# A change to a kernel

A Trainium2 kernel in Tile. Each change is traced through the code before it is run; then its result is given, and at the end why.

## The inputs

From the reference program:

~~~python
D_MODEL = 1024
BATCH = 1
SEQ = 2048
DEPTH = 1
D_PLE = 256
GRID_W = 64
D_NA = D_MODEL // 2
NA_HEADS = 8
NA_HEAD_DIM = D_NA // NA_HEADS
NA_WIN_H = 8
NA_WIN_W = 16
NA_QBLOCK_W = 16
NA_KBLOCK_W = 32
NA_BIAS_H = 2 * NA_WIN_H - 1
NA_BIAS_W = 2 * NA_WIN_W - 1
D_ML = D_MODEL - D_NA
ML_HEADS = 4
ML_HEAD_DIM = D_ML // ML_HEADS
ML_CONV = 5
ML_CHUNK = 128
N_GATES = 4 * ML_HEADS
D_IN = 3 * D_NA + 4 * D_ML + N_GATES
D_MIX = D_NA + D_ML
N_GROUPS = 4
EXPERTS_PER_GROUP = 8
N_EXPERTS = N_GROUPS * EXPERTS_PER_GROUP
TOP_K = 2
D_EXPERT = 512
MOE_BLOCK = 128
EPS = 1e-6
NEG_INF = -1e30
kernel_name = 'hybrid_na2d_mlstm_hmoe_encoder'
_drawn_inputs = setup_inputs
def setup_inputs(seed: int = 0) -> dict:
    key = jax.random.key(seed)
    ks = jax.random.split(key, 26)
    f32 = jnp.float32
    def nrm(k, shape, scale):
        return jax.random.normal(k, shape, f32) * scale
    def gain(k, shape):
        return 1.0 + nrm(k, shape, 0.02)
    f_bias = jnp.linspace(3.0, 6.0, ML_HEADS, dtype=f32)
    b_gate = jnp.concatenate([
        nrm(ks[2], (DEPTH, ML_HEADS), 0.1),
        f_bias + nrm(ks[3], (DEPTH, ML_HEADS), 0.1),
        nrm(ks[4], (DEPTH, ML_HEADS), 0.1),
        f_bias + nrm(ks[5], (DEPTH, ML_HEADS), 0.1)], axis=-1)
    return {
        'x': nrm(ks[0], (BATCH, SEQ, D_MODEL), 1.0),
        'p': nrm(ks[1], (DEPTH, BATCH, SEQ, D_PLE), 1.0),
        'w_in': nrm(ks[6], (DEPTH, D_MODEL, D_IN), D_MODEL ** -0.5),
        'b_gate': b_gate,
        'conv_w': nrm(ks[7], (DEPTH, ML_CONV, 2 * D_ML), ML_CONV ** -0.5),
        'conv_b': nrm(ks[8], (DEPTH, 2 * D_ML), 0.02),
        'rpb': nrm(ks[9], (DEPTH, NA_HEADS, NA_BIAS_H, NA_BIAS_W), 0.1),
        'g_na': gain(ks[10], (DEPTH, D_NA)),
        'g_ml': gain(ks[11], (DEPTH, D_ML)),
        'w_out': nrm(ks[12], (DEPTH, D_MIX, D_MODEL), D_MIX ** -0.5),
        'g_mix': gain(ks[13], (DEPTH, D_MODEL)),
        'g_moe': gain(ks[14], (DEPTH, D_MODEL)),
        'w_route_group': nrm(ks[15], (DEPTH, D_MODEL, N_GROUPS), D_MODEL ** -0.5),
        'b_route_group': nrm(ks[16], (DEPTH, N_GROUPS), 0.01),
        'w_route_expert': nrm(ks[17], (DEPTH, D_MODEL, N_EXPERTS), D_MODEL ** -0.5),
        'b_route_expert': nrm(ks[18], (DEPTH, N_EXPERTS), 0.01),
        'w_exp_gate': nrm(ks[19], (DEPTH, N_EXPERTS, D_MODEL, D_EXPERT), D_MODEL ** -0.5),
        'w_exp_up': nrm(ks[20], (DEPTH, N_EXPERTS, D_MODEL, D_EXPERT), D_MODEL ** -0.5),
        'w_exp_down': nrm(ks[21], (DEPTH, N_EXPERTS, D_EXPERT, D_MODEL), D_EXPERT ** -0.5),
        'g_ple': gain(ks[22], (DEPTH, D_MODEL)),
        'w_ple': nrm(ks[23], (DEPTH, D_PLE, D_MODEL), D_PLE ** -0.5),
        'w_ple_gate': nrm(ks[24], (DEPTH, D_MODEL, D_MODEL), D_MODEL ** -0.5),
        'g_final': gain(ks[25], (D_MODEL,)),
    }
def setup_inputs(seed=0):
    import zlib
    import numpy as np
    out = dict(_drawn_inputs(seed))
    spreads = {}
    factors = {'conv_b': 5.146,
     'g_na': 8.677,
     'g_ml': 16.028,
     'b_route_group': 29.642,
     'b_route_expert': 15.853,
     'g_ple': 64.0,
     'g_final': 7.855,
     'g_moe': 4.965}
    for name, (base, spread) in spreads.items():
        noise = np.random.default_rng([zlib.crc32(name.encode()), seed]).standard_normal(out[name].shape)
        drawn = base * np.exp(spread * noise) if base else spread * noise
        out[name] = jnp.asarray(drawn.astype(out[name].dtype))
    for name, factor in factors.items():
        out[name] = (out[name] * factor).astype(out[name].dtype)
    return out
~~~

## The kernel

This version passes the check below. Parts that the changes do not touch are left out, as marked.

~~~python
import math
from contextlib import ExitStack
import concourse.bass as bass
import concourse.tile as tile
from concourse import mybir
from concourse._compat import with_exitstack
F32 = mybir.dt.float32
R32 = mybir.dt.float32r
BF16 = mybir.dt.bfloat16
I32 = mybir.dt.int32
AF = mybir.ActivationFunctionType
OP = mybir.AluOpType
# ... lines 13 to 15 left out
S = 2048
D = 1024
# ... lines 18 to 20 left out
def bcast_rows(ap, n, parts=128, off=0):
    return bass.AP(tensor=ap.tensor, offset=ap.offset + off, ap=[[0, parts], [1, n]])
# ... lines 23 to 29 left out
):
# ... lines 31 to 34 left out
    dpool = ctx.enter_context(tc.tile_pool(name="scratch", bufs=1, space=DRAM))
    cpool = ctx.enter_context(tc.tile_pool(name="consts", bufs=1))
# ... lines 37 to 41 left out
    vm_s = dpool.tile([S, 512], F32, name="vm_s")
# ... lines 43 to 56 left out
    def tok(c):
        return slice(c * 128, c * 128 + 128)
    def rsqrt(pool, ss, n, w):
# ... lines 60 to 67 left out
        for _ in range(3):
# ... lines 69 to 80 left out
    def split(hi, lo, src, sc=1.0):
        nc.scalar.activation(hi, src, AF.Copy, scale=sc)
        if isinstance(sc, float) and sc == 1.0:
            nc.vector.tensor_tensor(lo, src, hi.bitcast(F32), op=OP.subtract)
        else:
            nc.vector.scalar_tensor_tensor(lo, src, sc, hi.bitcast(F32), op0=OP.mult, op1=OP.subtract)
    def sb(stack, name, bufs, side=None):
        return stack.enter_context(tc.tile_pool(name=name, bufs=bufs, side=side, reuse_waits="tile"))
    def psb(stack, name, bufs, side=None):
        return stack.enter_context(tc.tile_pool(name=name, bufs=bufs, space=PSUM, side=side, reuse_waits="tile"))
# ... lines 91 to 95 left out
    kn_s = dpool.tile([S, 512], F32, name="kn_s")
    cb_s = dpool.tile([16, 128, 516], F32, name="cb_s")
# ... lines 98 to 100 left out
    KC0 = (0, 8, 24, 32)
    CT = (0, 1, 1, 2)
    RB = ((0, 0, 12, 0), (8, 4, 16, -4), (16, 12, 16, -4), (24, 20, 12, -4))
    u_c = cpool.tile([128, 8, 16], F32, name="u_c")
# ... lines 105 to 111 stand in the diff
        j2 = gp.tile([128, 128], I32, name="j2", tag="g_b")
        nc.gpsimd.iota(j2, pattern=[[1, 128]], base=-127, channel_multiplier=1)
        nc.vector.tensor_scalar(rev, j2, 0.0, None, op0=OP.is_equal)
        nc.vector.memset(ones, 1.0)
        def T(nm, tag=None):
            return gp.tile([128, 128], F32, name=nm, tag=tag or nm)
        def P(shape):
            return gps.tile(shape, F32, name="gps", tag="mm")
# ... lines 120 to 127 left out
        yield
# ... lines 129 to 132 left out
        nc.scalar.activation(e, e, AF.Exp, scale=-1.0)
# ... lines 134 to 152 left out
        yield
        yield
        yield
# ... lines 156 to 182 left out
        nc.scalar.activation(gd, gd, AF.Exp, scale=-1.0)
        dg = T("g_dg", "lf")
        nc.vector.tensor_scalar(dg, ident, wi[:, 127:128], None, op0=OP.mult)
        yield
        yield
        ps = P([128, 128])
        nc.tensor.matmul(ps, ones, dg, start=True, stop=True)
        nc.vector.tensor_copy(dcb.rearrange("p g c -> p (g c)"), ps)
# ... lines 191 to 196 left out
        for src, dst in ((u, u_c), (ws, ws_c), (gd, gd_c)):
            t = turned(src)
            yield
# ... lines 200 to 204 left out
        for src, dst in ((nm, nm_s), (wi, wi_s)):
            t = turned(src)
            yield
# ... lines 208 to 211 left out
    def na_phase(wk, psc):
        v_r = v_s.rearrange("(r c) d -> r c d", c=64)
        qhs, kls = [], []
        for i in range(2):
# ... lines 216 to 223 stand in the diff
        def prep(u):
            pr, hg, h, j = units[u]
            K0 = 12 * pr
            if h % 8 == 0 and j == 0:
                for i in range(2):
                    nc.gpsimd.dma_start(kls[i][64:128, :], na_bad[pr])
            if h % 4 == 0 and j == 0:
                vL = []
                for rg in range(5):
# ... lines 233 to 246 stand in the diff
                ksl = slice(K0 * 64, K0 * 64 + 1280)
                kh = kh_s[h, :, ksl]
                nc.gpsimd.dma_start(kd, bass.AP(tensor=kh.tensor, offset=kh.offset,
                                                ap=[[0, 2], [S, 64], [1, 1280]]))
                nc.gpsimd.dma_start(kl[0:64, :], kl_s[h, :, ksl])
                bt = wk.tile([128, 528], F32, name="bt")
                nc.sync.dma_start(bt, bass.AP(tensor=rp_s.tensor, offset=rp_s.offset + h * 128 * RW + 255,
                                              ap=[[RW, 128], [1, 528]]))
                cur["k"] = kd, kl, bt
            r0 = RB[pr * 2 + j][0]
            qt = wk.tile([128, 512], R32, name="qt")
# ... lines 258 to 260 left out
            mn = wk.tile([128, 4], F32, name="mn", bufs=3)
            sm = wk.tile([128, 4], F32, name="sm", bufs=3)
            return cur["k"] + (cur["v"], cur["o"][j], qt, qh, mn, sm)
        def score(u, cb, t):
            pr, hg, h, j = units[u]
            kd, kl, bt, vL, o_all, qt, qh, mn, sm = t
# ... lines 267 to 276 left out
            pt = wk.tile([128, 512], F32, name="pt", tag="pt", bufs=3)
# ... lines 278 to 280 left out
            nc.scalar.activation(pt[:, :n], pt[:, :n], AF.Exp, bias=mn[:, cb:cb + 1], scale=-1.0,
                                 accum_out=sm[:, cb:cb + 1])
            return pt
        def turn_p(u, cb, pt):
            pr, hg, h, j = units[u]
# ... lines 286 to 289 left out
            pT = wk.tile([128, 4, 128], F32, name="pT")
# ... lines 291 to 295 left out
        def weigh_v(u, cb, pT, t, po):
            pr, hg, h, j = units[u]
            kd, kl, bt, vL, o_all, qt, qh, mn, sm = t
# ... lines 299 to 302 left out
            for c in range(nch):
                nc.tensor.matmul(po[:, cb, :], pT[:, c, :], vL[rl // 4 + c][cb][:, hc:hc + 64],
                                 start=(c == 0), stop=(c == nch - 1))
            if cb == 3:
                rs = wk.tile([128, 4, 1], F32, name="rs")
                nc.vector.reciprocal(rs[:, :, 0], sm)
                nc.vector.tensor_tensor(o_all[:, :, hc:hc + 64], po, rs.to_broadcast([128, 4, 64]), op=OP.mult)
                if h % 4 == 3:
                    finish(o_all, r0, hg)
        def steps():
# ... lines 313 to 315 left out
            for i in range(n + 2):
# ... lines 317 to 321 left out
                yield
                if 1 <= i <= n:
                    u, cb = divmod(i - 1, 4)
                    Q[i - 1] = turn_p(u, cb, P.pop(i - 1))
                if 2 <= i:
# ... lines 327 to 329 left out
                    weigh_v(u, cb, Q.pop(i - 2), T[u], O[u])
                    if cb == 3:
                        del T[u], O[u]
        def finish(o_all, r0, hg):
            ss = wk.tile([128, 4, 4], F32, name="ss_o")
            for cp in range(2):
                sq = wk.tile([128, 8, 64], F32, name="sq_o", tag="pt", bufs=3)
                nc.scalar.activation(sq.rearrange("p a b -> p (a b)"),
                                     o_all[:, cp * 2:cp * 2 + 2, :].rearrange("p a b -> p (a b)"), AF.Square)
                nc.vector.tensor_reduce(ss[:, cp * 2:cp * 2 + 2, :].rearrange("p a b -> p (a b)"), sq,
                                        axis=AX.X, op=OP.add)
            r = rsqrt(wk, ss.rearrange("p a b -> p (a b)"), 64, 16)
# ... lines 342 to 353 stand in the diff
            pass
    def pull(g, n=1):
        for _ in range(n):
            if next(g, self_) is self_:
                return False
        return True
    self_ = object()
    wo = ExitStack()
    na = ExitStack()
    with ExitStack() as ph:
        apool = sb(ph, "a_act", 2)
        epool = sb(ph, "a_ev", 2)
        pmm = psb(ph, "a_mm", 3)
        gml = epool.tile([128, 512], F32, name="gml", bufs=1)
        cw = epool.tile([128, CONV, 8], F32, name="cw", bufs=1)
        cb_ = epool.tile([128, 8], F32, name="cb_", bufs=1)
        tail = epool.tile([128, 8, 4], F32, name="tail", bufs=1)
        wpools = []
        def load_w(c0, w, sc=1.0):
            wpool = wpools[-1]
            pieces = []
            for k0 in range(0, 8, 2):
                raw = wpool.tile([128, 2, w], F32, name="w_raw", tag="w_raw", bufs=3)
                nc.sync.dma_start(raw, w_in[k0 * 128:(k0 + 2) * 128, c0:c0 + w].rearrange("(k p) c -> p k c", p=128))
                hi = wpool.tile([128, 2, w], R32, name="w_hi", tag="w_hi")
                lo = wpool.tile([128, 2, w], R32, name="w_lo", tag="w_lo")
                split(hi, lo, raw, sc)
                pieces.append((hi, lo))
            return pieces
        aT = {}
        def norm_tile(xpool, ptp, b, t):
            if t == 0:
                aT[b] = tuple(apool.tile([128, 8, 512], R32, name=n_, tag=n_) for n_ in ("a_hi", "a_lo"))
            hi, lo = aT[b]
            r0 = b * 512 + t * 128
            xt = xpool.tile([128, D], F32, name="xt", bufs=3)
            nc.sync.dma_start(xt, x[r0:r0 + 128, :])
            xn = xpool.tile([128, D], F32, name="xn")
            if r0 == 0:
                nc.sync.dma_start(gm, bcast_rows(g_mix, D))
            r = rms_scale(xpool, xt, D, xn)
            nc.vector.scalar_tensor_tensor(xn, xt, r, gm, op0=OP.mult, op1=OP.mult)
            for k0 in (0, 4):
                tp = ptp.tile([128, 4, 128], F32, name="tp")
                for k in range(4):
                    nc.tensor.transpose(tp[:, k, :], xn[:, (k0 + k) * 128:(k0 + k + 1) * 128], ident)
                split(hi[:, k0:k0 + 4, t * 128:(t + 1) * 128], lo[:, k0:k0 + 4, t * 128:(t + 1) * 128], tp)
        def norm_block(xpool, ptp, b):
            for t in range(4):
                norm_tile(xpool, ptp, b, t)
        def group(ps, pairs):
            n = len(pairs)
            cols, c = 0, ps.shape[1]
            for i, (l_, r_) in enumerate(pairs):
                nc.tensor.matmul(ps, l_, r_, start=(i == 0), stop=(i == n - 1))
                cols += c
                if cols >= FILL and i < n - 1:
                    cols = 0
                    yield
        def col_group(W, ct, b):
            hi, lo = aT[b]
            ps = pmm.tile([128, 512], F32, name="mm")
            sl = slice(ct * 128, ct * 128 + 128)
            pairs = []
            for k in range(8):
                wh, wl = (w_[:, k % 2, sl] for w_ in W[k // 2])
                pairs += [(wh, hi[:, k, :]), (wh, lo[:, k, :]), (wl, hi[:, k, :])]
            yield from group(ps, pairs)
            return ps
        def row_group(W, w, b, t):
            hi, lo = aT[b]
            ps = pmm.tile([128, 512], F32, name="mm")
            sl = slice(t * 128, t * 128 + 128)
            pairs = []
            for k in range(8):
                wh, wl = (w_[:, k % 2, :w] for w_ in W[k // 2])
                pairs += [(hi[:, k, sl], wh), (hi[:, k, sl], wl), (lo[:, k, sl], wh)]
            yield from group(ps[:, :w], pairs)
            return ps
        def do_qk(W, u, b, pool, is_k):
            for ct in range(2):
                h0 = u * 4 + ct * 2
                ps = yield from col_group(W, ct, b)
                eh = pool.tile([128, 512], R32, name="eh")
                el = pool.tile([128, 512], R32, name="el")
                if is_k:
                    split(eh, el, ps)
                else:
                    perm = "p (c i j) -> p i c j"
                    split(eh.rearrange(perm, c=4, i=8), el.rearrange(perm, c=4, i=8),
# ... lines 444 to 450 left out
                yield
        def do_v(W, u, b, ts=range(4)):
            for t in ts:
                ps = yield from row_group(W, 256, b, t)
                ev = epool.tile([128, 512], F32, name="ev")
                nc.scalar.activation(ev[:, :256], ps[:, :256], AF.Copy)
# ... lines 457 to 465 stand in the diff
                nv = max(0, min(512 - c0, 260))
                no = max(0, min(1024 - c0, 260)) - nv
                if nv:
                    nc.scalar.activation(ev[:, :nv], ps[:, :nv], AF.Copy)
                    nc.scalar.dma_start(vm_s[tok(tt), c0:c0 + nv], ev[:, :nv])
                if no:
                    oc = c0 + nv - 512
                    eo = ev[:, nv:nv + no]
                    nc.scalar.activation(eo, ps[:, nv:nv + no], AF.Tanh, scale=0.5)
                    nc.vector.scalar_tensor_tensor(eo, eo, 1.0, gml[:, oc:oc + no], op0=OP.add, op1=OP.mult)
                    nc.gpsimd.dma_start(so_s[tok(tt), oc:oc + no], eo)
                if u == 3:
                    gp = ps[:, 244:260].rearrange("p (d i h) -> p d i h", d=2, i=2)
                    bv = bg.rearrange("p (d i h) -> p d i h", d=2, i=2)
                    for d, cc in ((0, tt), (1, 15 - tt)):
                        nc.vector.tensor_tensor(g_i[:, d, :, cc], gp[:, d, 0, :], bv[:, d, 0, :], op=OP.add)
                        nc.vector.tensor_tensor(g_f[:, d, :, cc], gp[:, d, 1, :], bv[:, d, 1, :], op=OP.add)
                yield
        held = []
        def natural_k(left=0):
            while len(held) > left:
                h, t0, n, acc = held.pop(0)
                for j0 in (0, 512):
                    m = min(n - j0, 512)
                    if m <= 0:
                        continue
                    full, rest = divmod(m, 128)
                    tp = pmm.tile([128, 4, 128], F32, name="mm")
                    kt = epool.tile([128, 4, 128], F32, name="ev")
                    for j in range(0, m, 128):
                        w = min(128, m - j)
                        nc.tensor.transpose(tp[0:w, j // 128, :], acc[:, j0 + j:j0 + j + w], ident)
                    hs = slice(h * 128, h * 128 + 128)
                    r0 = t0 + j0
                    if full:
                        nc.scalar.activation(kt[:, :full, :], tp[:, :full, :], AF.Copy)
                        nc.scalar.dma_start(kn_s[r0:r0 + full * 128, hs].rearrange("(j p) e -> p j e", p=128),
                                            kt[:, :full, :])
                    if rest:
                        nc.scalar.activation(kt[0:rest, full, :], tp[0:rest, full, :], AF.Copy)
                        nc.scalar.dma_start(kn_s[r0 + full * 128:r0 + m, hs], kt[0:rest, full, :])
        def do_mqk(W, u, b):
            for ct in range(2):
                c = u * 2 + ct
                z = epool.tile([128, 520], F32, name="z")
                o0 = 2 if b == 0 else 4
                if b == 0:
                    nc.vector.memset(z[:, 0:2], 0.0)
                else:
                    nc.vector.tensor_copy(z[:, 0:4], tail[:, c, :])
# ... lines 516 to 528 stand in the diff
                                                   op0=OP.mult, op1=OP.add)
                nc.scalar.activation(z[:, :n], acc[:, :n], AF.Tanh)
                if c < 4:
                    nc.vector.tensor_scalar(z[:, :n], z[:, :n], 1.0, 128.0 ** -0.5, op0=OP.add, op1=OP.mult)
                    nc.vector.tensor_tensor(acc[:, :n], acc[:, :n], z[:, :n], op=OP.mult)
                else:
                    nc.vector.scalar_tensor_tensor(acc[:, :n], z[:, :n], 1.0, acc[:, :n], op0=OP.add, op1=OP.mult)
                nc.gpsimd.dma_start(qk_s[c * 128:c * 128 + 128, t0:t0 + n], acc[:, :n])
                if c >= 4:
# ... lines 538 to 544 stand in the diff
            def unit(kind, u):
                if kind == "q":
                    return load_w(u * 256, 256, 0.125), lambda W, b: do_qk(W, u, b, xpool, False)
                if kind == "k":
                    return load_w(512 + u * 256, 256), lambda W, b: do_qk(W, u, b, xpool, True)
                if kind == "v":
                    return load_w(1024 + u * 256, 256), lambda W, b: do_v(W, u, b)
                if kind == "g":
                    return load_w(2560 + u * 260, 260), lambda W, b: do_vog(W, u, b)
                return load_w(1536 + u * 256, 256), lambda W, b: do_mqk(W, u, b)
            def run(units, blocks):
                us = [unit(*u) for u in units]
                for b in blocks:
                    for W, f in us:
                        drain(f(W, b))
            def late(units, blocks):
                us = [unit(*units[0])]
                for i in range(len(units)):
                    if i + 1 < len(units):
                        us.append(unit(*units[i + 1]))
                    W, f = us[i]
# ... lines 566 to 572 stand in the diff
                for u in range(2):
                    drain(do_v(Wv[u], u, 0, (t,)))
            Wq = unit("q", 0)
            norm_block(xpool, ptp, 1)
            drain(Wq[1](Wq[0], 0))
# ... lines 578 to 583 stand in the diff
            nc.sync.dma_start(cb_, conv_b[0].rearrange("(c p) -> p c", p=128))
            for t_ in (gml, cw, cb_):
                nc.vector.tensor_scalar(t_, t_, 0.5, None, op0=OP.mult)
            rt = xpool.tile([8, 26, 32], F32, name="xt", bufs=3)
            nc.vector.memset(rt, 0.0)
            nc.sync.dma_start(rt[:, 5:20, 0:31], rpb[0])
            for i in range(8):
                nc.sync.dma_start(bass.AP(tensor=rp_s.tensor, offset=rp_s.offset + i * (16 * RW + 32),
                                          ap=[[128 * RW, 8], [RW + 1, 16], [1, 832]]),
# ... lines 593 to 619 stand in the diff
    w2 = cpool.tile([128, 16], F32, name="w2")
    lcs = ExitStack()
    lc = sb(lcs, "l_c", 1)
    with ExitStack() as ph:
        lw = sb(ph, "l_w", 2)
        pqk = psb(ph, "l_qk", 1)
        pst = psb(ph, "l_st", 2)
        io = lc.tile([128, 128], F32, name="io")
# ... lines 628 to 633 stand in the diff
            nc.vector.tensor_scalar(m[:, 0, :], ji, 0.0, NEG, op0=op, op1=OP.mult)
            mk.append(m.to_broadcast([128, 4, 128]))
        gmo = lc.tile([128, D], F32, name="gmo")
        nc.sync.dma_start(gmo, bcast_rows(g_moe, D))
# ... lines 638 to 681 stand in the diff
            kT = lw.tile([128, 4, 128], F32, name="kT")
            nc.sync.dma_start(kT, qv[:, 4:8, tok(c)])
            qk = pqk.tile([128, 4, 128], F32, name="qk")
            for h in range(4):
                nc.tensor.matmul(qk[:, h, :], kT[:, h, :], qT[:, h, :], start=True, stop=True)
            out_ = []
            for d in range(2):
                cc = c if d == 0 else 15 - c
                bc = lw.tile([128, 4, 128], F32, name="bc")
                nc.sync.dma_start(bc, bass.AP(tensor=nm_s.tensor, offset=nm_s.offset + (d * 64 + cc) * 128,
                                              ap=[[0, 128], [2048, 4], [1, 128]]))
                qw = lw.tile([128, 4, 128], F32, name="qw", bufs=4)
                nc.sync.dma_start(qw, bass.AP(tensor=wi_s.tensor, offset=wi_s.offset + (d * 64 + cc) * 128,
                                              ap=[[0, 128], [2048, 4], [1, 128]]))
                nc.gpsimd.tensor_tensor(bc, bc, mk[d], op=OP.add)
                nc.gpsimd.tensor_tensor(qw, qw, qT, op=OP.mult)
                E = lw.tile([128, 4, 128], F32, name="E", bufs=4)
                for h in range(4):
                    nc.scalar.activation(E[:, h, :], bc[:, h, :], AF.Exp, bias=u_c[:, d * 4 + h, cc:cc + 1])
                nc.vector.tensor_tensor(E, qk, E, op=OP.mult)
# ... lines 702 to 736 stand in the diff
        for k in range(8):
            raw = lw.tile([128, D], F32, name="wo_raw", tag="tT", bufs=1)
# ... lines 739 to 745 stand in the diff
        pmm = psb(ph, "l_mm", 3)
        def mix(c, d, hf, Eq, v1, Cd):
            cc = c if d == 0 else 15 - c
            E, qw = Eq
            dn = lw.tile([128, 4], F32, name="dn")
            for hp_ in range(2):
                nd = pnd.tile([128, 2, 129], F32, name="nd", tag="nd")
                for j in range(2):
                    h = hp_ * 2 + j
                    nc.tensor.matmul(nd[:, j, :], E[:, h, :], v1[:, h, :], start=True, stop=False)
                    nc.tensor.matmul(nd[:, j, :], qw[:, h, :], Cd[:, h, :], start=False, stop=True)
                dv = dn[:, hp_ * 2:hp_ * 2 + 2]
                gv = gd_c[:, d * 4 + hp_ * 2:d * 4 + hp_ * 2 + 2, cc]
# ... lines 759 to 761 left out
                for j in range(2):
                    h = hp_ * 2 + j
                    src = nd[:, j, 0:128]
                    if d == 0:
                        nc.scalar.activation(hf[:, h, :], src, AF.Copy, scale=dn[:, h:h + 1])
# ... lines 767 to 769 left out
        def head_norm(hf, so):
            ss = lw.tile([128, 4], F32, name="ss_m")
            sq = lw.tile([128, 128], F32, name="sq_m", bufs=1)
            for h in range(4):
                nc.scalar.activation(sq, hf[:, h, :], AF.Square, accum_out=ss[:, h:h + 1])
            r = rsqrt(lw, ss, 128, 4)
# ... lines 776 to 778 left out
        def turn(c, hf):
            yn = lw.tile([128, 512], F32, name="yn")
            nc.sync.dma_start(yn, yn_s[tok(c), :])
            yh = lw.tile([128, 8, 128], R32, name="yh")
            yl = lw.tile([128, 8, 128], R32, name="yl")
            for k0 in (0, 4):
                ty = pmm.tile([128, 4, 128], F32, name="mm")
# ... lines 786 to 788 left out
                split(yh[:, k0:k0 + 4, :], yl[:, k0:k0 + 4, :], ty)
            return yh, yl
        def project(c2, yh, yl, hx):
            ps = pmm.tile([128, 512], F32, name="mm")
# ... lines 793 to 809 left out
                tp = pmm.tile([128, 4, 128], F32, name="mm")
# ... lines 811 to 815 left out
            lg = pmm.tile([128, 36], F32, name="mm")
# ... lines 817 to 826 left out
        og = lc.tile([128, 16, 4], F32, name="og")
        sm = [lc.tile([128, 16], F32, name=f"sm{j}") for j in range(6)]
        def tt(o, a, b_, op):
            nc.vector.tensor_tensor(o, a, b_, op=op)
        def be(ap, n=32, c=16):
            return ap.rearrange("p (o e) -> p o e", o=1).to_broadcast([128, c, n])
        def top_two(ca, cb):
            nb = cb - ca
            cc = slice(ca, cb)
            def b3(ap, n):
                return ap[:, cc].rearrange("p (c o) -> p c o", o=1).to_broadcast([128, nb, n])
            def red(o, src, op):
                nc.vector.tensor_reduce(o[:, cc], src[:, cc], axis=AX.X, op=op)
            def first_max(m, ix, eq, src, n):
                e_ = eq[:, cc]
                red(m, src, OP.max)
                tt(e_, src[:, cc], b3(m, n), OP.is_lt)
# ... lines 844 to 847 left out
            g_, e_, f_ = gl[:, cc], el[:, cc], el2[:, cc]
            tt(g_, logit[:, cc, 0:4], be(br[:, 0:4], 4, nb), OP.add)
            tt(e_, logit[:, cc, 4:36], be(br[:, 4:36], 32, nb), OP.add)
            first_max(gm_, ix, og, gl, 4)
            tt(g_, g_, b3(gm_, 4), OP.subtract)
            nc.scalar.activation(g_, g_, AF.Exp)
            red(gs, gl, OP.add)
            nc.vector.tensor_scalar(og[:, cc], og[:, cc], 1.0, 1e30, op0=OP.subtract, op1=OP.mult)
            tt(e_.rearrange("p c (g k) -> p c g k", g=4), e_.rearrange("p c (g k) -> p c g k", g=4),
               og[:, cc].rearrange("p c (g o) -> p c g o", o=1).to_broadcast([128, nb, 4, 8]), OP.add)
            first_max(m1, ix, oh1, el, 32)
            nc.vector.scalar_tensor_tensor(f_, oh1[:, cc], NEG, e_, op0=OP.mult, op1=OP.add)
            first_max(m2, ix, oh2, el2, 32)
            tt(oh[:, cc], oh1[:, cc], oh2[:, cc], OP.add)
# ... lines 862 to 864 left out
            m1, m2, gs, zs = m1[:, cc], m2[:, cc], gs[:, cc], zs[:, cc]
# ... lines 866 to 868 left out
            tt(m2, m2, zs, OP.mult)
            tt(m1, m2, zs, OP.add)
            nc.vector.reciprocal(m1, m1)
            nc.vector.reciprocal(gs, gs)
# ... lines 873 to 879 stand in the diff
                if 0 <= c1 < 16:
                    Eqs, (v1, Cb, kn, so) = s0.pop(c1)
# ... lines 882 to 892 stand in the diff
                    s1[c1] = hf
                if 0 <= c2 < 16:
                    s2[c2] = turn(c2, s1.pop(c2))
                if 0 <= c3 < 16:
                    yh, yl = s2.pop(c3)
                    hx = lw.tile([128, D], F32, name="hx")
                    nc.sync.dma_start(hx, x[tok(c3), :])
                    project(0, yh, yl, hx)
                if 0 <= c4 < 16:
                    hx4, r4 = s3.pop(c4)
                    tT = turn_t(hx4)
                if i < 16:
                    s0[i] = scores(i), sides(i)
                if 0 <= c3 < 16:
                    project(1, yh, yl, hx)
                    s3[c3] = norm_t(c3, hx)
# ... lines 909 to 912 left out
    wo.close()
    if stop <= 3:
        return
    idx = cpool.tile([128, NT], I32, name="idx")
    dst = cpool.tile([128, NT], I32, name="dst")
    eid = cpool.tile([1, 32], I32, name="eid")
    oid = cpool.tile([1, NOV], I32, name="oid")
    novr = cpool.tile([1, 1], I32, name="novr")
    with ExitStack() as ph:
        pp = sb(ph, "p_w", 2, "right")
        pps = psb(ph, "p_ps", 2)
        rp = sb(ph, "r_w", 1, "right")
        rps = psb(ph, "r_ps", 1)
# ... lines 926 to 1047 left out
            tp = pps.tile([128, 2, 128], F32, name="ptp")
# ... lines 1049 to 1055 left out
                ps = pps.tile([128, 512], F32, name="pmm")
# ... lines 1057 to 1067 left out
    with ExitStack() as ph:
        NPC = 14
        wp = ph.enter_context(tc.tile_pool(name="m_w", reuse_waits="tile", bufs=NPC))
        pgu = ph.enter_context(tc.tile_pool(name="m_gu", reuse_waits="tile", bufs=4, space=PSUM))
        ptr = ph.enter_context(tc.tile_pool(name="m_tr", reuse_waits="tile", bufs=2, space=PSUM))
        py = ph.enter_context(tc.tile_pool(name="m_y", reuse_waits="tile", bufs=2, space=PSUM))
# ... lines 1074 to 1078 left out
        def piece(src, sc=1.0):
            raw = wp.tile([128, D], F32, name="m_raw", tag="m_raw", bufs=4)
            nc.sync.dma_start(raw.rearrange("p (k c) -> p k c", k=src.shape[1]), src)
            hi = wp.tile([128, D], R32, name="m_hi", tag="m_hi")
            lo = wp.tile([128, D], R32, name="m_lo", tag="m_lo")
# ... lines 1084 to 1089 left out
        def turn_in(pool, src, n, nm, bufs, out_):
            hi = pool.tile([128, n, 128], R32, name=nm + "h", bufs=bufs)
            lo = pool.tile([128, n, 128], R32, name=nm + "l", bufs=bufs)
# ... lines 1093 to 1099 left out
        def transposed(pool, src, n, nm, bufs):
            out_ = []
            drain(turn_in(pool, src, n, nm, bufs, out_))
# ... lines 1103 to 1114 left out
        with tc.tile_pool(name="m_x", reuse_waits="tile", bufs=2) as mp:
# ... lines 1116 to 1141 left out
            def down(h_, weights, ds_, side=None, again=False):
# ... lines 1143 to 1147 left out
                    ps_y = py.tile([128, 512], F32, name="py")
                    prod([(ps_y, hh, hl)], weights, 1024, c2 * 512)
                    nc.scalar.activation(yo[:, c2 * 512:c2 * 512 + 512], ps_y, AF.Copy)
                st = nc.gpsimd.indirect_dma_start(
# ... lines 1152 to 1171 left out
            with tc.For_i(0, nov) as j:
# ... lines 1173 to 1180 left out
                drain(turn_x(gather([ox]), xs))
# ... lines 1182 to 1184 left out
                us = banks(xs)
# ... lines 1186 to 1196 left out
            with tc.manual_schedule(engines={mybir.EngineType.PE}):
                xs = []
                drain(turn_x(xg0, xs))
                last = None
                for n, r in enumerate(order + [None]):
# ... lines 1202 to 1240 left out
                    else:
                        wup = pieces(w_exp_up, ev)
                        us = banks(xs)
# ... lines 1244 to 1246 left out
                        drain(tx)
# ... lines 1248 to 1252 left out
        ep = ph.enter_context(tc.tile_pool(name="e_x", reuse_waits="tile", bufs=2))
# ... lines 1254 to 1324 left out
def kernel(**inputs):
# ... lines 1326 to 1329 left out
    for name, a in host_arrays(inputs).items():
        arrays[f"in_{name}_dram"] = a
        args.append(nc.dram_tensor(f"in_{name}_dram", a.shape, mybir.dt.from_np(a.dtype), kind="ExternalInput").ap())
    args.append(nc.dram_tensor("out_0_dram", (1, S, D), F32, kind="ExternalOutput").ap())
# ... lines 1334 to 1337 left out
~~~

## The check

Each version is built for the chip and then run in the instruction-level simulator with its race detector on. The run must end, and the outputs must be finite and agree with the reference within bounds. A version can fail by a data race, a semaphore race, a deadlock, NaN or inf, wrong values, a read of memory that it has not written, or a refusal by the build. The simulator fills memory that was never written with NaN and refuses most reads of bytes that still belong to an earlier tile. Tile gives a tile its slot at its first write; tiles of one tag take their slots in the order in which the code first writes them, while other ready work may be reordered; a deadlock over slots is found when the kernel is built. The race detector takes semaphore waits and drains, with what follows from them, as order. Queue order serves between TensorE's matmuls and transposes, except in the row-tile case below; on another engine it does not order a compute instruction's write after an earlier compute instruction's read, whatever the distance. It also counts as data races, when nothing orders them, two engines on one PSUM bank and 32-partition quadrant, reads included; two matmuls from different row tiles of one tiling mode into one bank and quadrant; and two Pool instructions in which different Q7 cores both read or both write the same 16 partitions, the cores being counted from each operand's start partition. A wait on an engine's compute instruction covers its earlier compute instructions. Most reads of SBUF or PSUM bytes last written under another tensor's name are refused, padding included.

## Change 1, to the kernel above

~~~diff
--- before.py
+++ after.py
@@ -105,7 +105,6 @@
     ws_c = cpool.tile([128, 8, 16], F32, name="ws_c")
     gd_c = cpool.tile([128, 8, 16], F32, name="gd_c")
     dcb = cpool.tile([128, 8, 16], F32, name="dcb")
-    logit = cpool.tile([128, 16, 36], F32, name="logit")
     rev = cpool.tile([128, 128], F32, name="rev")
     ones = cpool.tile([128, 128], F32, name="ones")
     def gate_prep(gp, gps):
@@ -216,8 +215,6 @@
             qhs.append(wk.tile([128, 512], R32, name=f"qh{i}", bufs=1))
             kls.append(wk.tile([128, 1280], R32, name=f"kl{i}", bufs=1))
             nc.gpsimd.dma_start(qhs[i][64:128, :], na_hot[i])
-        gna = wk.tile([128, 512], F32, name="gna", bufs=1)
-        nc.sync.dma_start(gna, bcast_rows(g_na, 512))
         units = [(pr, hg, h, j) for pr in range(2) for hg in range(2) for h in range(hg * 4, hg * 4 + 4)
                  for j in range(2)]
         cur = {}
@@ -233,14 +230,14 @@
                     r_ = K0 + 4 * rg
                     vL.append([])
                     for cb in range(4):
-                        t = wk.tile([128, 256], F32, name="vL", tag="vL", bufs=22)
+                        t = wk.tile([128, 256], F32, name="vL", tag="vL", bufs=20)
                         nc.sync.dma_start(t, v_r[r_:r_ + 4, KC0[cb]:KC0[cb] + 32, hg * 256:hg * 256 + 256])
                         vL[-1].append(t)
                 cur["v"] = vL
                 cur["o"] = {}
             if h % 4 == 0:
                 cur["o"] = dict(cur["o"])
-                cur["o"][j] = wk.tile([128, 4, 256], F32, name="o_all", bufs=3)
+                cur["o"][j] = wk.tile([128, 4, 256], F32, name="o_all", bufs=2)
             if j == 0:
                 kd = wk.tile([128, 1280], R32, name="kd")
                 kl = kls[h % 2]
@@ -342,12 +339,52 @@
             rv = r.rearrange("p (a o) -> p a o", o=1).to_broadcast([128, 16, 64])
             ov = o_all.rearrange("p a (b d) -> p (a b) d", d=64)
             nc.vector.tensor_tensor(ov, ov, rv, op=OP.mult)
-            g_ = gna[:, hg * 256:hg * 256 + 256].rearrange("p (o d) -> p o d", o=1).to_broadcast([128, 4, 256])
-            nc.gpsimd.tensor_tensor(o_all, o_all, g_, op=OP.mult)
             for cb in range(4):
                 nc.gpsimd.dma_start(yv[r0:r0 + 8, cb * 16:cb * 16 + 16, hg * 256:hg * 256 + 256], o_all[:, cb, :])
         yv = yn_s.rearrange("(r c) d -> r c d", c=64)
         return steps()
+    def load_vm(pool, c, n):
+        v1 = pool.tile([128, 4, 129], F32, name="v1", bufs=n)
+        nc.sync.dma_start(v1[:, :, 0:128], vm_s[tok(c), :].rearrange("p (h e) -> p h e", h=4))
+        nc.vector.memset(v1[:, :, 128:129], 1.0)
+        return v1
+    def load_kn(pool, c, n):
+        kn = pool.tile([128, 4, 128], F32, name="kn", bufs=n)
+        nc.sync.dma_start(kn, kn_s[tok(c), :].rearrange("p (h e) -> p h e", h=4))
+        return kn
+    def new_state(psp, tag, d, cc, C, Cn, kn, vw, hps=(0, 1)):
+        for hp in hps:
+            st = psp.tile([128, 2, 129], F32, name="st", tag=tag)
+            for j in range(2):
+                h = hp * 2 + j
+                nc.tensor.matmul(st[:, j, :], kn[:, h, :], vw[:, h, :], start=True, stop=True)
+            for j in range(2):
+                h = hp * 2 + j
+                nc.vector.scalar_tensor_tensor(Cn[:, h, :], C[:, h, :], dcb[:, d * 4 + h, cc:cc + 1], st[:, j, :],
+                                               op0=OP.mult, op1=OP.add)
+    def state(pool, n):
+        return pool.tile([128, 4, 129], F32, name="Cn", tag="C", bufs=n)
+    def zero_state(pool, n):
+        C = state(pool, n)
+        nc.vector.memset(C, 0.0)
+        return C
+    def backward(pool, psp, tag):
+        C = zero_state(pool, 2)
+        kn = load_kn(pool, 15, 2)
+        for c in range(15, -1, -1):
+            nc.gpsimd.dma_start(cb_s[c], C.rearrange("p h e -> p (h e)"))
+            if c:
+                v1 = load_vm(pool, c, 1)
+                kx = load_kn(pool, c - 1, 2) if c > 1 else None
+                yield
+                vw = pool.tile([128, 4, 129], F32, name="vw", bufs=1)
+                for h in range(4):
+                    nc.scalar.activation(vw[:, h, :], v1[:, h, :], AF.Copy, scale=ws_c[:, 4 + h, 15 - c:16 - c])
+                Cn = state(pool, 2)
+                new_state(psp, tag, 1, 15 - c, C, Cn, kn, vw, (0,))
+                yield
+                new_state(psp, tag, 1, 15 - c, C, Cn, kn, vw, (1,))
+                C, kn = Cn, kx
     FILL = 8 * 512
     def drain(g):
         for _ in g:
@@ -457,9 +494,9 @@
                 r0 = b * 512 + t * 128
                 nc.scalar.dma_start(v_s[r0:r0 + 128, u * 256:u * 256 + 256], ev[:, :256])
                 yield
-        def do_vog(W, u, b):
+        def do_vog(W, u, b, ts=range(4)):
             c0 = u * 260
-            for t in range(4):
+            for t in ts:
                 ps = yield from row_group(W, 260, b, t)
                 ev = epool.tile([128, 512], F32, name="ev")
                 tt = b * 4 + t
@@ -516,13 +553,13 @@
                 if b == 3:
                     nc.vector.memset(z[:, 516:518], 0.0)
                 ps = yield from col_group(W, ct, b)
-                natural_k()
+                natural_k(1)
                 nc.scalar.activation(z[:, o0:o0 + 512], ps, AF.Copy)
                 if b < 3:
                     nc.vector.tensor_copy(tail[:, c, :], z[:, o0 + 508:o0 + 512])
                 n = (510, 512, 512, 514)[b]
                 t0 = 0 if b == 0 else b * 512 - 2
-                acc = epool.tile([128, 520], F32, name="acc")
+                acc = epool.tile([128, 520], F32, name="acc", bufs=3)
                 nc.scalar.activation(acc[:, :n], z[:, 0:n], AF.Identity, bias=cb_[:, c:c + 1], scale=cw[:, 0, c:c + 1])
                 for j in range(1, CONV):
                     nc.vector.scalar_tensor_tensor(acc[:, :n], z[:, j:j + n], cw[:, j, c:c + 1], acc[:, :n],
@@ -538,7 +575,7 @@
                     held.append((c - 4, t0, n, acc))
                 yield
         with ExitStack() as p0:
-            wpools.append(sb(p0, "a_w0", 12))
+            wpools.append(sb(p0, "a_w0", 8))
             xpool = sb(p0, "a_x", 2)
             ptp = psb(p0, "a_tp", 2)
             gm = xpool.tile([128, D], F32, name="gm", bufs=1)
@@ -566,7 +603,11 @@
                     for b in blocks:
                         yield from f(W, b)
             norm_tile(xpool, ptp, 0, 0)
-            Wv = [unit("v", 0)[0], unit("v", 1)[0]]
+            p00 = ExitStack()
+            Wv = [unit("v", 0)[0]]
+            wpools.append(sb(p00, "a_w2", 4))
+            Wv.append(unit("v", 1)[0])
+            wpools.pop()
             for t in range(4):
                 if t:
                     norm_tile(xpool, ptp, 0, t)
@@ -578,6 +619,7 @@
             for u in range(2):
                 drain(do_v(Wv[u], u, 1))
             drain(Wq[1](Wq[0], 1))
+            p00.close()
             nc.sync.dma_start(gml, bcast_rows(g_ml, 512))
             for j in range(CONV):
                 nc.sync.dma_start(cw[:, j, :], conv_w[0, j].rearrange("(c p) -> p c", p=128))
@@ -593,27 +635,43 @@
                                   rt.rearrange("h (o a) b -> h o (a b)", o=1).to_broadcast([8, 16, 832]))
             for u in (("q", 1), ("k", 0), ("k", 1), ("m", 0), ("m", 1), ("m", 2), ("m", 3), ("g", 0), ("g", 1)):
                 run([u], (0, 1))
-            run([("g", 2), ("g", 3)], (0, 1))
+            us = [unit("g", u) for u in (2, 3)]
+            for W, f in us:
+                drain(f(W, 0))
+            for t in range(4):
+                drain(do_vog(us[0][0], 2, 1, (t,)))
+                norm_tile(xpool, ptp, 2, t)
             natural_k()
-            norm_block(xpool, ptp, 2)
-            norm_block(xpool, ptp, 3)
-            run([("q", 0), ("q", 1)], (2, 3))
-            for u in (("k", 0), ("k", 1), ("v", 0), ("v", 1)):
+            drain(us[1][1](us[1][0], 1))
+            us = [unit("k", u) for u in (0, 1)]
+            t = 0
+            for W, f in us:
+                for _ in f(W, 2):
+                    if t < 4:
+                        norm_tile(xpool, ptp, 3, t)
+                        t += 1
+            for W, f in us:
+                drain(f(W, 3))
+            for u in (("q", 0), ("q", 1), ("v", 0), ("v", 1)):
                 run([u], (2, 3))
         gw = sb(ph, "g_w", 1)
         wpools.append(sb(ph, "a_w1", 6))
         nas = na_phase(sb(na, "n_w", 2, "right"), psb(na, "n_sc", 2, "right"))
         with tc.manual_schedule(engines={mybir.EngineType.PE}):
-            fill = late([("g", 3), ("g", 0), ("g", 1), ("g", 2)] + [("m", u) for u in (2, 3, 0, 1)], (2, 3))
+            fill = late([("g", 3), ("m", 2), ("m", 3), ("g", 0), ("g", 1), ("g", 2), ("m", 0), ("m", 1)], (2, 3))
             gate = gate_prep(gw, pmm)
+            bw = backward(sb(ph, "b_w", 1), pmm, "mm")
             n = 0
             while pull(fill):
                 pull(nas)
                 if n >= 20:
                     pull(gate)
+                if n == 44:
+                    natural_k()
+                if n >= 76:
+                    pull(bw)
                 n += 1
-            drain(gate)
-            natural_k()
+            drain(bw)
     if stop <= 2:
         return
     w1 = cpool.tile([128, 16], F32, name="w1")
@@ -628,6 +686,7 @@
         nc.gpsimd.iota(io, pattern=[[1, 128]], base=0, channel_multiplier=0, allow_small_or_imprecise_dtypes=True)
         oh1 = lc.tile([128, 16, 32], F32, name="oh1")
         oh2 = lc.tile([128, 16, 32], F32, name="oh2")
+        logit = lc.tile([128, 16, 36], F32, name="logit")
         mk = []
         for d, op in ((0, OP.is_lt), (1, OP.is_gt)):
             m = lc.tile([128, 1, 128], F32, name=f"mk{d}")
@@ -638,44 +697,17 @@
         wr = lc.tile([128, 8, 36], F32, name="wr")
         nc.sync.dma_start(wr[:, :, 0:4], w_route_group[0].rearrange("(k p) g -> p k g", p=128))
         nc.sync.dma_start(wr[:, :, 4:36], w_route_expert[0].rearrange("(k p) g -> p k g", p=128))
+        gnc = lc.tile([128, 4], F32, name="gnc")
+        nc.sync.dma_start(gnc, g_na.rearrange("o (k p) -> p (o k)", p=128))
         gmc = lc.tile([128, 8], F32, name="gmc")
         nc.sync.dma_start(gmc, g_moe.rearrange("o (k p) -> p (o k)", p=128))
         nc.vector.tensor_tensor(wr, wr, gmc.rearrange("p (k o) -> p k o", o=1).to_broadcast([128, 8, 36]), op=OP.mult)
         qv = qk_s.rearrange("(h p) s -> p h s", p=128)
-        def load_vm(c):
-            v1 = lw.tile([128, 4, 129], F32, name="v1", bufs=3)
-            nc.sync.dma_start(v1[:, :, 0:128], vm_s[tok(c), :].rearrange("p (h e) -> p h e", h=4))
-            nc.vector.memset(v1[:, :, 128:129], 1.0)
-            return v1
-        def weigh(d, cc, v1, act=False):
+        def weigh(d, cc, v1):
             vw = lw.tile([128, 4, 129], F32, name="vw")
-            if act:
-                for h in range(4):
-                    nc.scalar.activation(vw[:, h, :], v1[:, h, :], AF.Copy, scale=ws_c[:, d * 4 + h, cc:cc + 1])
-                return vw
             wv = ws_c[:, d * 4:d * 4 + 4, cc:cc + 1]
             nc.gpsimd.tensor_tensor(vw, v1, wv.to_broadcast([128, 4, 129]), op=OP.mult)
             return vw
-        def new_state(d, cc, C, Cn, kn, vw, hps=(0, 1)):
-            for hp in hps:
-                st = pst.tile([128, 2, 129], F32, name="st")
-                for j in range(2):
-                    h = hp * 2 + j
-                    nc.tensor.matmul(st[:, j, :], kn[:, h, :], vw[:, h, :], start=True, stop=True)
-                for j in range(2):
-                    h = hp * 2 + j
-                    nc.vector.scalar_tensor_tensor(Cn[:, h, :], C[:, h, :], dcb[:, d * 4 + h, cc:cc + 1], st[:, j, :],
-                                                   op0=OP.mult, op1=OP.add)
-        def state():
-            return lw.tile([128, 4, 129], F32, name="Cn", tag="C", bufs=3)
-        def zero_state():
-            C = state()
-            nc.vector.memset(C, 0.0)
-            return C
-        def load_kn(c):
-            kn = lw.tile([128, 4, 128], F32, name="kn", bufs=3)
-            nc.sync.dma_start(kn, kn_s[tok(c), :].rearrange("p (h e) -> p h e", h=4))
-            return kn
         def scores(c):
             qT = lw.tile([128, 4, 128], F32, name="qT")
             nc.sync.dma_start(qT, qv[:, 0:4, tok(c)])
@@ -702,35 +734,20 @@
                 out_.append((E, qw))
             return out_
         def sides(c):
-            v1 = load_vm(c)
+            v1 = load_vm(lw, c, 3)
             Cb = lw.tile([128, 4, 129], F32, name="Cb")
             nc.sync.dma_start(Cb, cb_s[c].rearrange("p (h e) -> p h e", h=4))
-            kn = load_kn(c)
+            kn = load_kn(lw, c, 3)
             so = lw.tile([128, 4, 128], F32, name="so")
             nc.sync.dma_start(so, so_s[tok(c), :].rearrange("p (h e) -> p h e", h=4))
             return v1, Cb, kn, so
+        s0, s1, s2, s3 = {}, {}, {}, {}
         with tc.manual_schedule(engines={mybir.EngineType.PE}):
-            s0, s1, s2, s3 = {}, {}, {}, {}
-            C = zero_state()
-            ld = {c: (load_kn(c), load_vm(c)) for c in (15, 14, 13)}
-            pull(nas, 6)
-            for c in range(15, -1, -1):
-                nc.gpsimd.dma_start(cb_s[c], C.rearrange("p h e -> p (h e)"))
-                if c > 2:
-                    ld[c - 3] = load_kn(c - 3), load_vm(c - 3)
-                if c:
-                    kn, v1 = ld.pop(c)
-                    vw = weigh(1, 15 - c, v1, True)
-                    pull(nas)
-                    Cn = state()
-                    new_state(1, 15 - c, C, Cn, kn, vw, (0,))
-                    pull(nas)
-                    new_state(1, 15 - c, C, Cn, kn, vw, (1,))
-                    C = Cn
-                if c == 2:
-                    E0 = scores(0)
-            s0[0] = E0, sides(0)
-            drain(nas)
+            n = 0
+            while pull(nas):
+                n += 1
+                if n == 8:
+                    s0[0] = scores(0), sides(0)
         na.close()
         wopool = sb(wo, "wo", 2, "right")
         his, los = [], []
@@ -739,7 +756,7 @@
             nc.sync.dma_start(raw, w_out[0, k * 128:(k + 1) * 128, :])
             hi = wopool.tile([128, D], R32, name="wo_hi", bufs=8)
             lo = wopool.tile([128, D], R32, name="wo_lo", bufs=8)
-            split(hi, lo, raw)
+            split(hi, lo, raw, gnc[:, k:k + 1] if k < 4 else 1.0)
             his.append(hi)
             los.append(lo)
         pnd = psb(ph, "l_nd", 2)
@@ -873,7 +890,7 @@
             tt(m1, m1, gs, OP.mult)
             tt(w1[:, cc], zs, m1, OP.mult)
             tt(w2[:, cc], m2, m1, OP.mult)
-        C = zero_state()
+        C = zero_state(lw, 3)
         with tc.manual_schedule(engines={mybir.EngineType.PE}):
             for i in range(1, 20):
                 c1, c2, c3, c4 = i - 1, i - 2, i - 3, i - 4
@@ -882,11 +899,11 @@
                     hf = lw.tile([128, 4, 128], F32, name="hf")
                     if c1 < 15:
                         vw = weigh(0, c1, v1)
-                        Cn = state()
-                        new_state(0, c1, C, Cn, kn, vw, (0,))
+                        Cn = state(lw, 3)
+                        new_state(pst, "st", 0, c1, C, Cn, kn, vw, (0,))
                     mix(c1, 0, hf, Eqs[0], v1, C)
                     if c1 < 15:
-                        new_state(0, c1, C, Cn, kn, vw, (1,))
+                        new_state(pst, "st", 0, c1, C, Cn, kn, vw, (1,))
                         C = Cn
                     mix(c1, 1, hf, Eqs[1], v1, Cb)
                     head_norm(hf, so)
~~~

### Trace

1. Hunks in order:
- `logit` leaves `cpool` (16·36·4 = 2304 B).
- `gna` and its DMA go (2048 B). `vL` goes 22 to 20 slots, `o_all` 3 to 2.
- `finish` loses the `gna` product on Pool. New helpers and the generator `backward` use pools and a PSUM tag passed in.
- `do_vog` gains `ts`.
- `natural_k()` becomes `natural_k(1)`; `acc` goes to 3 slots.
- `a_w0` 12 to 8; `a_w2` (4) lives in `p00`.
- Block 2 is normed between g2's row groups, block 3 at the first four yields of k0's `f(W, 2)`; k now runs before q.
- The late order changes, `backward` runs from n = 76, and `drain(gate)` goes.
- `logit` and `gnc` enter `lc`. The old backward loop goes; `scores(0)` runs at n == 8.
- `w_out` rows k < 4 are scaled by `gnc`. The forward loop passes `lw`, `pst`, "st".

2. `vL`: one (pr, hg) loads 5·4 = 20 tiles, exactly the slots. Can the next set's loads wait on a read that waits on them? `weigh_v` runs two items behind, so the new DMAs are traced while up to two or more old items are unread. The new tiles are read only in `weigh_v` of the new unit, which follows every old `weigh_v` on PE. `qt`, `kd` and `bt` have other tags and may be scheduled ahead of waiting loads. With 22 slots most loads waited too. No cycle.

3. `o_all`: units run h outer, j inner, so j = 0 and j = 1 live through four heads. The next group's j = 0 tile is first written by the product at cb == 3 of its first unit. Both old tiles have had `finish` traced by then, the j = 1 one in the unit just before. Two slots are enough.

4. `gna` replaced: is the gain still applied once, on the right rows? `gnc` is `"o (k p) -> p (o k)"`, so `gnc[p, k]` = g_na[128k+p]. The w_out piece k holds rows 128k+p. `turn` loads `yn` of 512 columns and fills eight 128-wide chunks. The transposes that place them are left out, but D_MIX = D_NA + D_ML puts the attention half first. In `split`, an AP `sc` is no float, so lo = src·sc − hi and hi = Copy(scale·src). ACT takes a [128,1] scale and Vector a [P,1] scalar, both per the Trainium skill (ScalarE and VectorE pages). `gnc` is DMA-written in `lc` before this loop. Value preserved.

5. First weight loads: `a_w0` w_hi has 8 slots: Wv[0] takes 4 and Wq 4. Wv[1] takes the 4 of `a_w2`, then `wpools.pop()` restores `a_w0`. `p00` is opened last on the left side and closed after the last `do_v(Wv[u], u, 1)`, so stack order holds. q1 needs the Wv[0] slots, whose reads are all traced. Later, pairs g2+g3 and k0+k1 use 8. Size: `a_w0` (3+16)·2080 = 39520 and `a_w2` (3+8)·2048 = 22528, total 62048 against 27·2080 = 56160. With `apool` 65536, the ev/x pools near 50 KB and constants near 5 KB, the sum is about 182 KB; room remains.

6. Block slots: `a_hi`/`a_lo` have 2. `norm_tile(…, 2, 0)` needs block 0's slot. Both g2 and g3 ran `f(W, 0)` before, so block 0 has no later reader. Block 3 takes block 1's slot after `drain(us[1][1](us[1][0], 1))`. In the k0 loop `f(W, 2)` yields 3 per ct, 6 in all, so t reaches 4 before `f(W, 3)`. g2 block 1 gets t = 0..3 through `ts`. Coverage of units: q, k, v for 2,3 in p0; g and m late. Complete.

7. `held`: on each ct with c >= 4, `natural_k(1)` leaves at most one, then one new `acc` is appended: at most 2 live, 3 slots. The p0 remainder is flushed by `natural_k()` before block 2 work.

8. Late counts. A g row group is 24 matmuls of 260 columns; 16·260 = 4160 reaches 4096, so one inner yield plus one: 2 per tile, 8 per block, 16 per unit. An m col group yields at 8 and 16, plus one: 3, so 6 per block, 12 per unit. Total 64+48 = 112 if `late` only forwards. g3: n 0–15; m2, m3: 16–39; g0: 40–55; g1: 56–71; g2: 72–87; m0, m1: 88–111.
At n = 44 the two held (c = 6, 7 of block 3) are flushed, so kn_s is whole. One fill group is open then, leaving 2 `mm` slots for the four transposed tiles, each freed by its ACT copy. No cycle.
vm_s columns 0–511 come from g0 and g1, done at n = 71. `backward` starts at 76: kn_s and vm_s reads follow writers.

9. Is `gate` complete before 76? It reads g_i/g_f, finished at n = 15, and gets 56 pulls from n = 20 to 75, 92 in all. Printed yields are eleven when the loops of three and two are expanded, plus unseen ones. Hidden lines would need some 45 more yields to break this. `ws_c` and `dcb` are therefore very probably written before the first read.

10. `backward` by hand. c = 15: stores C0, loads v1(15) and kn(14), vw, Cn1. c = 14: stores C1, loads kn(13) into kn(15)'s slot, whose two halves are traced. Cn2 takes C0's slot, its store and four reads being earlier. v1 and vw with one slot each follow their last reads. c = 1: kx None, kn is chunk 1. c = 0: stores cb_s[0] and ends. Yields 30, finished near n = 106, and `drain(bw)` covers any rest. `st` in tag "mm" is 1032 B, in one bank; it is written and evacuated inside one pull, so it holds no slot over an open fill group. The two start=True groups are closed one after the other on disjoint columns, so cleared bits harm nothing. vw reads v1 in full: DMA columns 0–127, memset column 128. Scale column 15−c equals the old cc.

11. Late SBUF growth: `b_w` = 2080·4 + 4096 = 12416, acc +2080, minus 8192 in `n_w` and 2304 for logit: +4000 B. Printed parts: apool 65536, epool about 16864, `a_w1` 15·2080 = 31200, `n_w` about 72500, `b_w` 12416, constants about 5 KB: some 203.6 KB decimal, against about 208 KiB (about 212,800). About 9.2 KB is left for `g_w`, about 18 tiles of 512 B. Its list is left out, so the total cannot be formed; the cuts to `vL`, `o_all`, `gna` move with the addition.

12. l phase: `nas` makes 32·4+2 = 130 yields; 112 are consumed, 18 remain, so n == 8 is reached and `s0[0]` exists. `scores(0)` reads qk_s, nm_s, wi_s, `u_c`, all written; `sides(0)` reads cb_s[0], stored in step 10. `logit` is in `lc`, opened before `route` and `top_two`; its writer `route` precedes its reader `top_two` as before.

13. Weighing: no fault found. The riskiest accesses are `backward`'s first reads of kn_s at n = 76 and of `ws_c` at n = 77, closed by the flush at `if n == 44` and by 56 gate pulls. What remains is late SBUF space, with unseen `g_w` tiles. A pass is forecast.

Verdict before the run: it passes the check (chance of passing: 82 in 100).

### Result

The version passed the check.

## Why change 1 passed

A near version produced NaN or inf:

~~~text
NonfiniteError: kn_s_80 has 32768 nan elements, 50%
~~~

From that version to this one:

~~~diff
--- before.py
+++ after.py
@@ -667,10 +667,9 @@
                 if n >= 20:
                     pull(gate)
-                if n >= 80:
+                if n == 44:
+                    natural_k()
+                if n >= 76:
                     pull(bw)
                 n += 1
-            print("slices", n)
-            drain(gate)
-            natural_k()
             drain(bw)
     if stop <= 2:
~~~

`backward` now reads `kn_s` inside the fill loop, and its first pull calls `load_kn(pool, 15, 2)`. The last key tiles of block 3 must be in `kn_s` by then. With `natural_k(1)` in `do_mqk`, the m3 unit ends with two entries in `held`: c = 6 and c = 7, heads 2 and 3, t0 = 1534, n = 514. The m units resume only at n = 88 by the printed yields, so no other call flushes them before `backward` starts. The line that keeps this right is `if n == 44: natural_k()`: m3 ends at n = 39 and `backward` starts at `n >= 76`.

The near version had `n >= 80` and a single `natural_k()` after the loop. Chunk 15 is 128 rows of 512 columns, 65536 elements. Heads 2 and 3 are 256 of those columns, so 128·256 = 32768 elements, the message's "32768 nan elements, 50%". They were never written at that point in program order, and the simulator fills such memory with NaN. The rule: a read must be traced after its writer, because Tile orders only against writes already in the program.

`vm_s` columns 0 to 511 come from g0 and g1, done at n = 71, before either start.

On a chip. No chip run of this version is shown, and a pass in the simulator leaves that open.

The trace in hindsight. The forecast was right. Step 8 decided it: it places m3's end at n = 39, the flush at n = 44 and the first `backward` pull at n = 76, and notes that the flush makes `kn_s` whole. Step 7 is false where it says the remainder is flushed "before block 2 work": the four `norm_tile(xpool, ptp, 2, t)` calls stand before that `natural_k()`; the flush comes before block 3's norm tiles. This changes nothing. Step 9 rested on left-out lines of `gate_prep` for its yield count, and step 11 on the unseen `g_w` tiles; step 4 also leaned on hidden parts of `turn`. The pass settles that the gate values come before their reads, that the late pools fit, and that the gain lands on the right rows.

To carry over. When a consumer is moved into a loop whose producer defers its stores in a list, find what is still held at the consumer's first read and check that a full flush is traced before it.
